# A change to a kernel

A Trainium2 kernel in Tile for eight cores. Each change is traced through the code before it is run; then its result is given, and at the end why.

## The inputs

From the reference program:

~~~python
D_MODEL = 1024
BATCH = 1
SEQ = 512
DEPTH = 2
CHUNK = 64
Q_BLOCK = 128
N_MIXERS = 3
D_FF = 2816
EPS = 1e-6
A_HEADS = 8
A_KV_HEADS = 2
A_GROUP = A_HEADS // A_KV_HEADS
A_HEAD_DIM = 128
IDX_HEADS = 8
IDX_DIM = 64
TOPK_MAX = 256
A_SIZES = (A_HEADS * A_HEAD_DIM, A_KV_HEADS * A_HEAD_DIM, A_KV_HEADS * A_HEAD_DIM, IDX_HEADS * IDX_DIM, IDX_DIM, IDX_HEADS)
B_HEADS = 8
B_HEAD_DIM = 128
B_SIZES = (B_HEADS * B_HEAD_DIM, B_HEADS * B_HEAD_DIM, B_HEADS * B_HEAD_DIM, B_HEADS, B_HEADS * B_HEAD_DIM)
C_HEADS = 4
C_KEY_DIM = D_MODEL // 2
C_VAL_DIM = D_MODEL
C_HK = C_KEY_DIM // C_HEADS
C_HV = C_VAL_DIM // C_HEADS
C_GATE_RANK = 16
C_GATE_TAU = 16.0
C_SIZES = (C_KEY_DIM, C_KEY_DIM, C_VAL_DIM, C_VAL_DIM, C_GATE_RANK)
N_A = len(range(0, DEPTH, N_MIXERS))
N_B = len(range(1, DEPTH, N_MIXERS))
N_C = len(range(2, DEPTH, N_MIXERS))
kernel_name = "hybrid_dsa_fox_gla_macaron_adaln"
_drawn_inputs = setup_float32
def setup_float32(seed: int = 0) -> dict:
    key = jax.random.key(0)
    ks = jax.random.split(key, 24)
    nrm = lambda k, shape, s: jax.random.normal(k, shape, jnp.float32) * s
    D = D_MODEL
    return {
        "x": nrm(ks[0], (BATCH, SEQ, D), 1.0),
        "c": nrm(ks[1], (BATCH, D), 1.0),
        "mod_w": nrm(ks[2], (DEPTH, D, 9 * D), 0.5 * D ** -0.5),
        "mod_b": nrm(ks[3], (DEPTH, 9 * D), 0.02),
        "ffn1_w_gu": nrm(ks[4], (DEPTH, D, 2 * D_FF), D ** -0.5),
        "ffn1_w_down": nrm(ks[5], (DEPTH, D_FF, D), D_FF ** -0.5),
        "ffn2_w_gu": nrm(ks[6], (DEPTH, D, 2 * D_FF), D ** -0.5),
        "ffn2_w_down": nrm(ks[7], (DEPTH, D_FF, D), D_FF ** -0.5),
        "post_gain": 1.0 + nrm(ks[8], (DEPTH, D), 0.02),
        "dsa_w_in": nrm(ks[9], (N_A, D, sum(A_SIZES)), D ** -0.5),
        "dsa_q_gain": 1.0 + nrm(ks[10], (N_A, A_HEAD_DIM), 0.02),
        "dsa_k_gain": 1.0 + nrm(ks[11], (N_A, A_HEAD_DIM), 0.02),
        "dsa_w_out": nrm(ks[12], (N_A, A_HEADS * A_HEAD_DIM, D), (A_HEADS * A_HEAD_DIM) ** -0.5),
        "fox_w_in": nrm(ks[13], (N_B, D, sum(B_SIZES)), D ** -0.5),
        "fox_f_bias": jax.random.uniform(ks[14], (N_B, B_HEADS), jnp.float32, 1.0, 4.0),
        "fox_q_gain": 1.0 + nrm(ks[15], (N_B, B_HEAD_DIM), 0.02),
        "fox_k_gain": 1.0 + nrm(ks[16], (N_B, B_HEAD_DIM), 0.02),
        "fox_w_out": nrm(ks[17], (N_B, B_HEADS * B_HEAD_DIM, D), (B_HEADS * B_HEAD_DIM) ** -0.5),
        "gla_w_in": nrm(ks[18], (N_C, D, sum(C_SIZES)), D ** -0.5),
        "gla_w_gate_up": nrm(ks[19], (N_C, C_GATE_RANK, C_KEY_DIM), C_GATE_RANK ** -0.5),
        "gla_b_gate": nrm(ks[20], (N_C, C_KEY_DIM), 0.1),
        "gla_o_gain": 1.0 + nrm(ks[21], (N_C, C_HV), 0.02),
        "gla_w_out": nrm(ks[22], (N_C, C_VAL_DIM, D), C_VAL_DIM ** -0.5),
    }
def setup_float32(seed=0):
    import zlib
    import numpy as np
    out = dict(_drawn_inputs(seed))
    spreads = {}
    factors = {'dsa_q_gain': 8.0, 'dsa_k_gain': 8.0, 'fox_q_gain': 21.596, 'fox_k_gain': 8.0}
    for name, (base, spread) in spreads.items():
        noise = np.random.default_rng([zlib.crc32(name.encode()), seed]).standard_normal(out[name].shape)
        drawn = base * np.exp(spread * noise) if base else spread * noise
        out[name] = __import__('jax').numpy.asarray(drawn.astype(out[name].dtype))
    for name, factor in factors.items():
        out[name] = (out[name] * factor).astype(out[name].dtype)
    return out
def setup_inputs():
    return {k: jnp.asarray(v).astype(jnp.bfloat16) for k, v in setup_float32(0).items()}
~~~

## The kernel

This version passes the check below.

~~~python
import numpy as np
import ml_dtypes
import concourse.bass as bass
from concourse import mybir
AX = ("core_a", "core_b", "hbm")
RG = [list(range(8))]
F32 = mybir.dt.float32
F16 = mybir.dt.float16
BF = mybir.dt.bfloat16
ACT = mybir.ActivationFunctionType
ALU = mybir.AluOpType
AXX = mybir.AxisListType.X
EPS = 1e-6
NEG = -1e30
def input_shard_spec():
    return {
        "ffn1_w_down": (None, AX, None),
        "ffn2_w_down": (None, AX, None),
    }
def kernel(tc, ins, outs):
    nc = tc.nc
    out = outs[0]
    pid = nc.sync.partition_id()
    c_id = nc.inline_tensor(np.eye(128, dtype=np.float32).astype(ml_dtypes.bfloat16), name="c_id")
    tri = (np.arange(384)[None, :] >= np.arange(128)[:, None]).astype(ml_dtypes.bfloat16)
    c_tri = nc.inline_tensor(tri, name="c_tri")
    cm = np.where(np.arange(128)[None, :] <= np.arange(128)[:, None], 0.0, NEG).astype(ml_dtypes.bfloat16)
    c_cm = nc.inline_tensor(cm, name="c_cm")
    am = np.zeros((8, 32, 2, 512), np.float32)
    for c in range(8):
        for h in range(2):
            for t in range(32):
                tok = 256 * h + 32 * c + t
                am[c, t, h] = np.where(np.arange(512) < (tok // 64 + 1) * 64, 0.0, NEG)
    c_am = nc.inline_tensor(am.reshape(256, 1024).astype(ml_dtypes.bfloat16), name="c_am")
    ee = np.zeros((32, 4, 128), np.float32)
    for j in range(4):
        for i in range(32):
            ee[i, j, 32 * j + i] = 1.0
    c_ee = nc.inline_tensor(ee.reshape(32, 512).astype(ml_dtypes.bfloat16), name="c_ee")
    ii = np.zeros((128, 32), np.float32)
    ii[np.arange(128), np.arange(128) % 32] = 1.0
    c_ii = nc.inline_tensor(ii, name="c_ii")
    with tc.sbuf_pool(name="wt", bufs=1) as wt, \
            tc.sbuf_pool(name="st", bufs=1) as st, tc.sbuf_pool(name="wk", bufs=2) as wk, \
            tc.psum_pool(name="ps", bufs=2) as ps:
        nc.scalar.preload_act_table_set("natural_log_exp_and_others")
        epsc = st.tile([128, 1], F32, name="epsc")
        nc.vector.memset(epsc[:], EPS)
        rows = st.tile([32, 128], BF, name="rows")
        nc.vector.memset(rows[:], 0.0)
        nc.scalar.dma_start(out=rows[0:8, :], in_=ins["c"][0].rearrange("(k p) -> k p", p=128))
        ident_b = st.tile([128, 128], BF, name="ident_b")
        nc.scalar.dma_start(out=ident_b[:], in_=c_id[:, :])
        nc.scalar.dma_start(out=rows[8:24, :], in_=ins["post_gain"][:, :].rearrange("l (k p) -> (l k) p", p=128))
        for i, nm in enumerate(["dsa_q_gain", "dsa_k_gain", "fox_q_gain", "fox_k_gain"]):
            nc.scalar.dma_start(out=rows[24 + i:25 + i, :], in_=ins[nm][0:1, :])
        xr = st.tile([64, 1024], BF, name="xr")
        for h in range(2):
            nc.sync.dma_start(out=xr[32 * h:32 * h + 32, :], in_=ins["x"][0][bass.ds(pid * 32 + 256 * h, 32), :])
        chain = []
        def load(dst, src, free=False, **kw):
            d = nc.sync.dma_start(out=dst, in_=src, **kw)
            if not free:
                if len(chain) >= 2:
                    tc.add_manual_dep(d.ins, chain[-2].ins.name,
                                      mybir.DependencyInfo(mybir.DependencyClass.Sync, mybir.DependencyReason.DATA),
                                      reason="bounded loads in flight")
                chain.append(d)
        mod_groups = [(0, 0, 3), (0, 24, 6), (1, 0, 9)]
        mod_t, mod_b = [], []
        def mod_load(gi):
            layer, t0, T = mod_groups[gi]
            t = wt.tile([128, 8, T * 128], BF, name=f"modw{gi}", tag=("sh8", "sh12", "sh18")[gi])
            src = ins["mod_w"][layer].rearrange("(k p) f -> p k f", p=128)
            n = (1, 2, 4)[gi]
            for i in range(n):
                ks = slice(8 // n * i, 8 // n * (i + 1))
                load(t[:, ks], src[:, ks, bass.ds(pid * (T * 128) + t0 * 128, T * 128)], free=gi == 0)
            b = st.tile([1, T * 128], BF, name=f"modb{gi}")
            load(b[:], ins["mod_b"][layer:layer + 1, bass.ds(pid * (T * 128) + t0 * 128, T * 128)], free=gi == 0)
            mod_t.append(t)
            mod_b.append(b)
        ffn_w = {}
        def ffn_load(layer, which):
            g = wt.tile([128, 8, 352], BF, name=f"wg{layer}{which}", tag="wg", bufs=3)
            u = wt.tile([128, 8, 352], BF, name=f"wu{layer}{which}", tag="wu", bufs=3)
            d = wt.tile([128, 3, 1024], BF, name=f"wd{layer}{which}", tag="wd", bufs=3)
            src = ins[f"ffn{which}_w_gu"][layer].rearrange("(k p) f -> p k f", p=128)
            load(g[:], src[:, :, bass.ds(pid * 352, 352)])
            load(u[:], src[:, :, bass.ds(pid * 352 + 2816, 352)])
            sd = ins[f"ffn{which}_w_down"][layer]
            load(d[:, 0:2, :], sd[0:256, :].rearrange("(k p) d -> p k d", p=128))
            load(d[:96, 2, :], sd[256:352, :])
            ffn_w[(layer, which)] = (g, u, d)
        mod_load(0)
        ffn_load(0, 1)
        din = ins["dsa_w_in"][0].rearrange("(k p) f -> p k f", p=128)
        widx = wt.tile([128, 8, 584], BF, name="widx", tag="sh12")
        wiw = st.tile([128, 8, 8], BF, name="wiw")
        for i in range(2):
            load(widx[:, 4 * i:4 * i + 4], din[:, 4 * i:4 * i + 4, 1536:2120])
        wdup = wt.tile([128, 8, 9, 2, 64], BF, name="wdup", tag="sh18")
        for cp in range(2):
            nc.vector.tensor_copy(wdup[:, :, :, cp, :], widx[:, :, 0:576].rearrange("p k (h d) -> p k h d", d=64))
        nc.vector.tensor_copy(wiw[:], widx[:, :, 576:584])
        mod_load(1)
        am_b = st.tile([32, 2, 512], BF, name="am_b")
        load(am_b[:], c_am[bass.ds(pid * 32, 32), :].rearrange("p (h n) -> p h n", h=2))
        ii_f = st.tile([128, 32], F32, name="ii_f")
        load(ii_f[:], c_ii[:, :])
        wqkv = wt.tile([128, 3, 8, 128], BF, name="wqkv", tag="sh8")
        kv = nc.sync.snap((pid >> 2) * 128)
        load(wqkv[:, 0], din[:, :, bass.ds(pid * 128, 128)])
        load(wqkv[:, 1], din[:, :, bass.ds(kv + 1024, 128)])
        load(wqkv[:, 2], din[:, :, bass.ds(kv + 1280, 128)])
        ee_b = st.tile([32, 512], BF, name="ee_b")
        load(ee_b[:], c_ee[:, :])
        wo0 = wt.tile([128, 1, 1024], BF, name="wo0")
        load(wo0[:, 0], ins["dsa_w_out"][0][bass.ds(pid * 128, 128), :])
        ffn_load(0, 2)
        ffn_load(1, 1)
        mod_load(2)
        tri_b = st.tile([128, 384], BF, name="tri_b")
        load(tri_b[:], c_tri[:, :])
        cm_b = st.tile([128, 128], BF, name="cm_b")
        load(cm_b[:], c_cm[:, :])
        fin = ins["fox_w_in"][0].rearrange("(k p) f -> p k f", p=128)
        wf = wt.tile([128, 4, 8, 128], BF, name="wf", tag="sh8")
        for i, o in enumerate((2048, 1024, 0, 3080)):
            load(wf[:, i], fin[:, :, bass.ds(pid * 128 + o, 128)])
        wff = st.tile([128, 8], BF, name="wff")
        load(wff[:].unsqueeze(2), fin[:, :, bass.ds(pid + 3072, 1)], allow_slow_non_contiguous=True)
        fb = st.tile([128, 1], BF, name="fb")
        load(fb[:], ins["fox_f_bias"][0:1, bass.ds(pid, 1)].to_broadcast([128, 1]))
        wo1 = wt.tile([128, 1, 1024], BF, name="wo1")
        load(wo1[:, 0], ins["fox_w_out"][0][bass.ds(pid * 128, 128), :])
        ffn_load(1, 2)
        ident = st.tile([128, 128], F16, name="ident")
        nc.vector.tensor_copy(ident[:], ident_b[:])
        ones_d = st.tile([128, 128], BF, name="ones_d")
        nc.vector.memset(ones_d[:], 1.0 / 1024)
        ones_h = st.tile([128, 128], BF, name="ones_h")
        nc.vector.memset(ones_h[:], 1.0 / 128)
        ones_64 = st.tile([128, 128], F16, name="ones_64")
        nc.vector.memset(ones_64[:], 1.0 / 64)
        one2 = st.tile([1, 2], F16, name="one2")
        nc.vector.memset(one2[:], 0.0)
        nc.vector.memset(one2[:, 0:1], 1.0)
        one1 = st.tile([1, 1], F32, name="one1")
        nc.vector.memset(one1[:], 1.0)
        PB = {"a": 4, "b": 2, "c": 2}
        def pt(shape, dt=F32, tag="a"):
            return ps.tile(shape, dt, name="ps_" + tag, tag=tag, bufs=PB[tag])
        cps = pt([128, 32], BF, "b")
        nc.tensor.transpose(cps[:, 0:8], rows[0:8], ident_b[0:8, 0:8])
        ccol = st.tile([128, 8], F32, name="ccol")
        nc.vector.tensor_copy(ccol[:], cps[:, 0:8])
        condf = st.tile([128, 8], F32, name="condf")
        nc.vector.tensor_scalar(condf[:], ccol[:], -40.0, None, ALU.max)
        nc.scalar.activation(condf[:], condf[:], ACT.Exp, scale=-1.0)
        nc.vector.tensor_scalar(condf[:], condf[:], 1.0, None, ALU.add)
        nc.vector.reciprocal(condf[:], condf[:])
        nc.vector.tensor_tensor(condf[:], ccol[:], condf[:], ALU.mult)
        cond = st.tile([128, 8, 2], F16, name="cond")
        nc.vector.tensor_copy(cond[:, :, 0], condf[:])
        nc.vector.tensor_tensor(cond[:, :, 1], condf[:], cond[:, :, 0], ALU.subtract)
        cps2 = pt([128, 32], BF, "b")
        nc.tensor.transpose(cps2[:], rows[:], ident_b[0:32, 0:32])
        cols = st.tile([128, 32], F32, name="cols")
        nc.vector.tensor_copy(cols[:], cps2[:])
        qgs = st.tile([128, 2], F32, name="qgs")
        nc.vector.tensor_scalar(qgs[:, 0:1], cols[:, 24:25], 128 ** -0.5, None, ALU.mult)
        nc.vector.tensor_scalar(qgs[:, 1:2], cols[:, 26:27], 128 ** -0.5, None, ALU.mult)
        xs = [st.tile([128, 8, 32], F32, name=f"xs{h}") for h in range(2)]
        xps = pt([128, 8, 64], BF, "b")
        for dt in range(8):
            nc.tensor.transpose(xps[:, dt, :], xr[:, 128 * dt:128 * dt + 128], ident_b[0:64, 0:64])
        for h in range(2):
            nc.vector.tensor_copy(xs[h][:], xps[:, :, 32 * h:32 * h + 32])
        def allgather(dst, src, stream=None):
            with tc.collective(replica_groups=RG, shared_outs=[dst], sems=1, stream=stream) as cc:
                n = cc.remote_dma_broadcast_einops(dst, src, remote_sem=cc.sems[0], repeat="R p f -> S p R f")
                cc.wait_inc(cc.sems[0], n, acquire=[dst])
        def alltoall(dst, src, stream=None):
            with tc.collective(replica_groups=RG, shared_outs=[dst], sems=1, stream=stream) as cc:
                n = cc.remote_dma_broadcast_einops(dst, src, remote_sem=cc.sems[0], rearrange="R p S f -> S p R f")
                cc.wait_inc(cc.sems[0], n, acquire=[dst])
        mods = [[st.tile([128, 8], F32, name=f"mods{l}{j}") for j in range(9)] for l in range(2)]
        def mod_compute(gi):
            layer, t0, T = mod_groups[gi]
            p = pt([128, T, 2], F32, "b")
            for t in range(T):
                for k in range(8):
                    nc.tensor.matmul(p[:, t, :], mod_t[gi][:, k, 128 * t:128 * t + 128], cond[:, k, :],
                                     start=(k == 0), stop=False)
                nc.tensor.matmul(p[:, t, :], mod_b[gi][:, 128 * t:128 * t + 128], one2[:], start=False, stop=True)
            psb = wk.tile([128, T, 2], F32, name="modsb")
            nc.vector.tensor_copy(psb[:], p[:])
            o = wk.tile([128, T], F32, name=f"modo{gi}")
            nc.vector.tensor_tensor(o[:], psb[:, :, 0], psb[:, :, 1], ALU.add)
            g = st.tile([128, 8, T], F32, name=f"modg{gi}")
            allgather(g[:], o[:], "m")
            gf = g[:].rearrange("p r t -> p (r t)")
            for j in range(t0 // 8, (t0 + 8 * T) // 8):
                s = gf[:, 8 * j - t0:8 * j - t0 + 8]
                m = mods[layer][j]
                if j in (1, 4, 7):
                    nc.vector.tensor_scalar(m[:], s, 1.0, None, ALU.add)
                elif j in (2, 8):
                    nc.vector.tensor_scalar(m[:], s, 0.5, None, ALU.mult)
                else:
                    nc.vector.tensor_copy(m[:], s)
        def mcol(layer, j, dt):
            return mods[layer][j][:, dt:dt + 1]
        def mvec(layer, j):
            return mods[layer][j][:].unsqueeze(2).to_broadcast([128, 8, 32])
        def rstd(src):
            sq = wk.tile([128, 8, 32], BF, name="sq")
            nc.scalar.activation(sq[:], src, ACT.Square)
            ms = pt([128, 32], F32, "b")
            for dt in range(8):
                nc.tensor.matmul(ms[:], ones_d[:], sq[:, dt, :], start=(dt == 0), stop=(dt == 7))
            r = wk.tile([128, 32], F32, name="rstd")
            rq = wk.tile([128, 32], F32, name="rq")
            nc.scalar.activation(rq[:], ms[:], ACT.Ln, bias=epsc[:])
            nc.scalar.activation(r[:], rq[:], ACT.Exp, scale=-0.5)
            return r
        def bc_r(r):
            return r[:].unsqueeze(1).to_broadcast([128, 8, 32])
        def norm_mod(layer, j, h, split=False):
            r = rstd(xs[h][:])
            t = wk.tile([128, 8, 32], F32, name="nt")
            nc.vector.tensor_tensor(t[:], xs[h][:], mvec(layer, j + 1), ALU.mult)
            t2 = wk.tile([128, 8, 32], F32, name="nt2")
            nc.vector.tensor_tensor(t2[:], t[:], bc_r(r), ALU.mult)
            hown = wk.tile([128, 8, 32], F16, name="hown")
            lo = None
            if not split:
                nc.vector.tensor_tensor(hown[:], t2[:], mvec(layer, j), ALU.add)
            else:
                hf = wk.tile([128, 8, 32], F32, name="hf", bufs=1)
                lo = wk.tile([128, 8, 32], F16, name="hlo")
                nc.vector.tensor_tensor(hf[:], t2[:], mvec(layer, j), ALU.add)
                nc.vector.tensor_copy(hown[:], hf[:])
                nc.vector.tensor_tensor(lo[:], hf[:], hown[:], ALU.subtract)
            G = wk.tile([128, 8, 256], F16, name="G", bufs=4)
            allgather(G[:], hown[:].rearrange("p a b -> p (a b)"), h)
            return G, hown, lo
        def gview(G, dt):
            return G[:].rearrange("p r (a b) -> p r a b", a=8)[:, :, dt, :]
        def rb(ap):
            return ap.rearrange("p (r b) -> p r b", r=8)
        def logistic(dst, src, m):
            nc.scalar.activation(dst, src, ACT.Exp, scale=-1.0)
            nc.scalar.activation(dst, dst, ACT.Ln, bias=1.0)
            nc.scalar.activation(dst, dst, ACT.Exp, scale=-1.0)
        def down_rs(layer, j_gate, h, d, rhs):
            send = wk.tile([128, 8, 8, 32], F16, name="send")
            for dt in range(8):
                p = pt([128, 256], F32, "a")
                for ft, (a, m) in enumerate(rhs):
                    nc.tensor.matmul(p[:], d[:m, ft, 128 * dt:128 * dt + 128], a,
                                     start=(ft == 0), stop=(ft == len(rhs) - 1))
                dst = send[:, :, dt, :]
                src = p[:].rearrange("p (s b) -> p s b", s=8)
                if dt % 2 == 0:
                    nc.scalar.activation(dst, src, ACT.Copy, scale=mcol(layer, j_gate, dt))
                else:
                    nc.vector.tensor_scalar(dst, src, mcol(layer, j_gate, dt), None, ALU.mult)
            recv = wk.tile([128, 8, 256], F16, name="recv", bufs=2)
            alltoall(recv[:], send[:].rearrange("p s a b -> p s (a b)"), h)
            acc = pt([128, 256], F32, "c")
            for r in range(8):
                nc.tensor.matmul(acc[:], ident[:], recv[:, r, :], start=(r == 0), stop=(r == 7))
            xv = xs[h][:].rearrange("p a b -> p (a b)")
            nc.vector.tensor_tensor(xv, xv, acc[:], ALU.add)
        def ffn(layer, which, h, G, j_gate):
            g, u, d = ffn_w[(layer, which)]
            rhs = []
            for ft in range(3):
                m = 128 if ft < 2 else 96
                aT = wk.tile([128, 256], F16, name=f"aT{ft}")
                p = pt([128, 2, 256], F32, "a")
                for w_i, w in enumerate((g, u)):
                    for k in range(8):
                        nc.tensor.matmul(rb(p[:m, w_i, :]), w[:, k, 128 * ft:128 * ft + m], gview(G, k),
                                         start=(k == 0), stop=(k == 7))
                gx = wk.tile([128, 256], F32, name="gx")
                nc.vector.tensor_scalar(gx[:m], p[:m, 0, :], -40.0, None, ALU.max)
                s = wk.tile([128, 256], F32, name="silu")
                logistic(s[:m], gx[:m], m)
                w2 = wk.tile([128, 256], F32, name="gu")
                nc.vector.tensor_tensor(w2[:m], gx[:m], p[:m, 1, :], ALU.mult)
                nc.vector.tensor_tensor(aT[:m, :], w2[:m], s[:m], ALU.mult)
                rhs.append((aT[:m, :], m))
            down_rs(layer, j_gate, h, d, rhs)
        def proj(w, G):
            p = pt([128, 256], F32, "a")
            for k in range(8):
                nc.tensor.matmul(rb(p[:]), w[:, k, :], gview(G, k), start=(k == 0), stop=(k == 7))
            return p
        def headnorm(p, gain, o):
            sq = wk.tile([128, 256], BF, name="hsq")
            nc.scalar.activation(sq[:], p[:], ACT.Square)
            ms = pt([128, 256], F32, "a")
            nc.tensor.matmul(ms[:], ones_h[:], sq[:], start=True, stop=True)
            r = wk.tile([128, 256], F32, name="hr")
            nc.scalar.activation(r[:], ms[:], ACT.Ln, bias=epsc[:])
            nc.scalar.activation(r[:], r[:], ACT.Exp, scale=-0.5)
            nc.vector.scalar_tensor_tensor(o, p[:], gain, r[:], ALU.mult, ALU.mult)
        def vproj(w, G, h):
            p = proj(w, G)
            vf = wk.tile([128, 256], F16, name="vf")
            nc.scalar.copy(vf[:], p[:])
            vp = pt([128, 2, 128], F16, "b")
            for b in range(2):
                nc.tensor.transpose(vp[:, b, :], vf[:, 128 * b:128 * b + 128], ident[:])
            vT = st.tile([128, 2, 128], F16, name=f"vT{h}")
            nc.vector.tensor_copy(vT[:], vp[:])
            return vT
        def qk(S, qn, kn, b, n):
            nc.tensor.matmul(S[:, 0:n], qn[:, 128 * b:128 * b + 128], kn[:, 0:n], start=True, stop=False)
        def softmax_pv(i, S, vTs, oT):
            n = 128 * (i + 1)
            nm = wk.tile([128, 1], F32, name="nm")
            nc.vector.tensor_reduce(nm[:], S[:, 0:n], AXX, ALU.max, negate=True)
            P = wk.tile([128, 512], F16, name="P")
            sm = wk.tile([128, 1], F32, name="sm")
            nc.scalar.activation(P[:, 0:n], S[:, 0:n], ACT.Exp, bias=nm[:], accum_out=sm[:])
            rs = wk.tile([128, 1], F32, name="rs")
            nc.vector.reciprocal(rs[:], sm[:])
            dg = wk.tile([128, 128], F16, name="dg")
            nc.vector.tensor_scalar(dg[:], ident[:], rs[:], None, ALU.mult)
            pp = pt([128, 4, 128], F32, "a")
            for kt in range(i + 1):
                nc.tensor.matmul(pp[:, kt, :], P[:, 128 * kt:128 * kt + 128], dg[:], start=True, stop=True)
            PT = wk.tile([128, 4, 128], F16, name="PT")
            nc.vector.tensor_copy(PT[:, 0:i + 1, :], pp[:, 0:i + 1, :])
            for kt in range(i + 1):
                nc.tensor.matmul(oT[:, 128 * (i % 2):128 * (i % 2) + 128], vTs[kt // 2][:, kt % 2, :], PT[:, kt, :], start=(kt == 0), stop=(kt == i))
        kn0 = st.tile([128, 512], F16, name="kn0")
        D = {"KK": [], "vT": [], "qn": {}, "MB": {}, "G": {}}
        def dsa_index(h):
            nk = 256 * (h + 1)
            G, hi, lo = norm_mod(0, 3, h, split=True)
            D["G"][h] = G
            hl = wk.tile([128, 8, 2, 32], F16, name="hl", bufs=1)
            nc.vector.tensor_copy(hl[:, :, 0, :], hi[:])
            nc.vector.tensor_copy(hl[:, :, 1, :], lo[:])
            kp = pt([128, 2, 32], F32, "b")
            for k in range(8):
                nc.tensor.matmul(kp[:].rearrange("p a b -> p (a b)"), wdup[:, k, 8].rearrange("p a b -> p (a b)"), hl[:, k].rearrange("p a b -> p (a b)"), start=(k == 0), stop=(k == 7))
            kf = wk.tile([128, 32], F32, name="kf")
            nc.vector.tensor_copy(kf[:], kp[:, 1, :])
            nc.vector.tensor_tensor(kf[:], kf[:], kp[:, 0, :], ALU.add)
            kk = wk.tile([128, 2, 32], F16, name="kk")
            nc.vector.tensor_copy(kk[:, 0, :], kf[:])
            nc.vector.tensor_tensor(kk[:, 1, :], kf[:], kk[:, 0, :], ALU.subtract)
            KK = st.tile([128, 8, 64], F16, name=f"KK{h}")
            allgather(KK[:], kk[:].rearrange("p a b -> p (a b)"), h)
            D["KK"].append(KK)
            qp = pt([128, 8, 2, 32], F32, "a")
            for hd in range(8):
                for k in range(8):
                    nc.tensor.matmul(qp[:, hd].rearrange("p a b -> p (a b)"), wdup[:, k, hd].rearrange("p a b -> p (a b)"), hl[:, k].rearrange("p a b -> p (a b)"), start=(k == 0), stop=(k == 7))
            qf = wk.tile([128, 8, 32], F32, name="qf", bufs=1)
            nc.scalar.copy(qf[:], qp[:, :, 1, :])
            nc.vector.tensor_tensor(qf[:], qf[:], qp[:, :, 0, :], ALU.add)
            iq = wk.tile([128, 8, 32], F16, name="iq")
            nc.vector.tensor_copy(iq[:], qf[:])
            nc.vector.tensor_tensor(iq[64:128], qf[64:128], iq[64:128], ALU.subtract)
            wps = pt([128, 2], F32, "b")
            for q in range(4):
                n = 0
                for k in range(8):
                    for s in (hi, lo):
                        nc.tensor.matmul(wps[32 * q:32 * q + 32, :], s[:, k, :],
                                         wiw[:, k].rearrange("p (g t) -> p g t", t=4)[:, :, q],
                                         start=(n == 0), stop=(n == 15))
                        n += 1
            iw = wk.tile([128, 2], F32, name="iw")
            nc.vector.tensor_scalar(iw[:], wps[:], 8 ** -0.5 * 64 ** -0.5, None, ALU.mult)
            sp = pt([32, 512], F32, "a")
            for g in range(2):
                dp = pt([128, 512], F32, "a")
                for kh in range(h + 1):
                    kview = D["KK"][kh][:].rearrange("p r (z b) -> p r z b", z=2)
                    for z in range(2):
                        nc.tensor.matmul(rb(dp[:, 256 * kh:256 * kh + 256]), iq[:, 4 * g:4 * g + 4, :].rearrange("p a b -> p (a b)"),
                                         kview[:, :, z, :], start=(z == 0), stop=(z == 1))
                rl = wk.tile([128, 512], F32, name="rl")
                nc.vector.tensor_scalar(rl[:, 0:nk], dp[:, 0:nk], 0.0, iw[:, g:g + 1], ALU.max, ALU.mult)
                nc.tensor.matmul(sp[:, 0:nk], ii_f[:], rl[:, 0:nk], start=(g == 0), stop=(g == 1))
            work = [wk.tile([32, 512], F32, name=f"tk{i}", bufs=1) for i in range(2)]
            nc.vector.tensor_tensor(work[0][:, 0:nk], sp[:, 0:nk], am_b[:, h, 0:nk], ALU.add)
            cur = 0
            for it in range(16):
                m8 = wk.tile([32, 8], F32, name="m8")
                nc.vector.max(m8[:], work[cur][:, 0:nk])
                nc.vector.match_replace(work[1 - cur][:, 0:nk], m8[:], work[cur][:, 0:nk], -3e38)
                cur = 1 - cur
            bias = wk.tile([32, 512], BF, name="tkbias", bufs=1)
            t = wk.tile([32, 512], F32, name="rl")
            nc.vector.tensor_scalar(t[:, 0:nk], work[cur][:, 0:nk], -2e38, NEG, ALU.is_gt, ALU.mult)
            nc.vector.tensor_tensor(bias[:, 0:nk], t[:, 0:nk], am_b[:, h, 0:nk], ALU.min)
            MB = wk.tile([32, 8, nk], BF, name=f"MB{h}", bufs=1)
            allgather(MB[:], bias[:, 0:nk], h)
            D["MB"][h] = MB
        def dsa_proj(h):
            G = D["G"][h]
            D["qn"][h] = st.tile([128, 256], F16, name=f"qn{h}")
            headnorm(proj(wqkv[:, 0], G), qgs[:, 0:1], D["qn"][h][:])
            headnorm(proj(wqkv[:, 1], G), cols[:, 25:26], kn0[:, 256 * h:256 * h + 256])
            D["vT"].append(vproj(wqkv[:, 2], G, h))
        def dsa_attn(h):
            MB = D["MB"][h]
            oT = pt([128, 256], F32, "c")
            for b in range(2):
                i = 2 * h + b
                n = 128 * (i + 1)
                S = pt([128, 512], F32, "a")
                qk(S, D["qn"][h], kn0, b, n)
                for j in range(4):
                    nc.tensor.matmul(S[:, 0:n], ee_b[:, 128 * j:128 * j + 128], MB[:, 4 * b + j, 0:n], start=False, stop=(j == 3))
                softmax_pv(i, S, D["vT"], oT)
            o = wk.tile([128, 256], F16, name="o")
            nc.vector.tensor_copy(o[:], oT[:])
            down_rs(0, 5, h, wo0, [(o[:], 128)])
        kn1 = st.tile([128, 512], F16, name="kn1")
        ncum = st.tile([128, 512], F16, name="ncum")
        X = {"vT": [], "nh": []}
        def fox(h):
            G, _, _ = norm_mod(1, 3, h)
            zp = pt([1, 256], F32, "b")
            for k in range(8):
                nc.tensor.matmul(rb(zp[:]), wff[:, k:k + 1], gview(G, k), start=(k == 0), stop=(k == 7))
            zr = wk.tile([1, 256], F32, name="zr", bufs=1)
            nc.scalar.copy(zr[:], zp[:])
            zt = pt([128, 2], F32, "b")
            for b in range(2):
                nc.tensor.matmul(zt[:, b:b + 1], zr[:, 128 * b:128 * b + 128], one1[:], start=True, stop=True)
            qn = st.tile([128, 256], F16, name=f"qn{h}")
            headnorm(proj(wf[:, 2], G), qgs[:, 1:2], qn[:])
            headnorm(proj(wf[:, 1], G), cols[:, 27:28], kn1[:, 256 * h:256 * h + 256])
            z = wk.tile([128, 2], F32, name="fz")
            nc.vector.tensor_tensor(z[:], zt[:], fb[:].to_broadcast([128, 2]), ALU.add)
            a = wk.tile([128, 2], F32, name="fa")
            nc.vector.scalar_tensor_tensor(a[:], z[:], -1.0, z[:], ALU.mult, ALU.max)
            nc.scalar.activation(a[:], a[:], ACT.Exp, scale=-1.0)
            nc.scalar.activation(a[:], a[:], ACT.Ln, bias=1.0)
            nc.vector.tensor_scalar(z[:], z[:], 0.0, None, ALU.min)
            nlf = wk.tile([128, 2], F32, name="nlf")
            nc.vector.tensor_tensor(nlf[:], a[:], z[:], ALU.subtract)
            nh = st.tile([128, 2, 2], F16, name=f"nh{h}")
            nc.vector.tensor_copy(nh[:, 0, :], nlf[:])
            nc.vector.tensor_tensor(nh[:, 1, :], nlf[:], nh[:, 0, :], ALU.subtract)
            X["nh"].append(nh)
            cp = pt([128, 256], F32, "b")
            terms = [(X["nh"][0], tt, slice(0, 256), slice(128, 384)) for tt in range(2)] if h else []
            terms += [(nh, 0, slice(0, 256), slice(0, 256)), (nh, 1, slice(128, 256), slice(0, 128))]
            for ti, (src, tt, oc, tcs) in enumerate(terms):
                for s in range(2):
                    nc.tensor.matmul(cp[:, oc], src[:, s, tt:tt + 1].to_broadcast([128, 128]), tri_b[:, tcs],
                                     start=(ti == 0 and s == 0), stop=(ti == len(terms) - 1 and s == 1))
            nv = ncum[:, 256 * h:256 * h + 256]
            nc.vector.tensor_copy(nv, cp[:])
            nc.vector.tensor_tensor(nv[64:128], cp[64:128], nv[64:128], ALU.subtract)
            X["vT"].append(vproj(wf[:, 0], G, h))
            pg = proj(wf[:, 3], G)
            sg = wk.tile([128, 256], F32, name="sg")
            nc.vector.tensor_scalar(sg[:], pg[:], -40.0, None, ALU.max)
            logistic(sg[:], sg[:], 128)
            oT = pt([128, 256], F32, "c")
            for b in range(2):
                i = 2 * h + b
                n = 128 * (i + 1)
                S = pt([128, 512], F32, "a")
                qk(S, qn, kn1, b, n)
                nc.tensor.matmul(S[:, 0:n], ones_64[:], ncum[:, 0:n], start=False, stop=False)
                nc.tensor.matmul(S[:, n - 128:n], ident_b[:], cm_b[:], start=False, stop=True)
                softmax_pv(i, S, X["vT"], oT)
            o = wk.tile([128, 256], F16, name="o")
            nc.vector.tensor_tensor(o[:], oT[:], sg[:], ALU.mult)
            down_rs(1, 5, h, wo1, [(o[:], 128)])
        def post(layer, h):
            r = rstd(xs[h][:])
            pg = cols[:, 8 + 8 * layer:16 + 8 * layer].unsqueeze(2).to_broadcast([128, 8, 32])
            t = wk.tile([128, 8, 32], F32, name="nt")
            nc.vector.tensor_tensor(t[:], xs[h][:], pg, ALU.mult)
            dst = xs[h] if layer == 0 else wk.tile([128, 8, 32], BF, name="xb")
            nc.vector.tensor_tensor(dst[:], t[:], bc_r(r), ALU.mult)
            return dst
        def final(h):
            xb = post(1, h)
            op = pt([32, 8, 128], BF, "b")
            for dt in range(8):
                nc.tensor.transpose(op[:, dt, :], xb[:, dt], ident_b[:])
            ob = wk.tile([32, 1024], BF, name="ob", bufs=1)
            nc.vector.tensor_copy(ob[:], op[:].rearrange("p a b -> p (a b)"))
            full = wt.tile([32, 8, 1024], BF, name="full", tag="sh18")
            allgather(full[:], ob[:], h)
            nc.sync.dma_start(out=out[0, 256 * h:256 * h + 256, :].rearrange("(r i) d -> i r d", r=8), in_=full[:])
        g = {}
        def n(layer, j, h):
            g[h] = norm_mod(layer, j, h)[0]
        mod_compute(0)
        n(0, 0, 0)
        n(0, 0, 1)
        ga, gb = g[0], g[1]
        ffn(0, 1, 0, ga, 2)
        mod_compute(1)
        dsa_index(0)
        ffn(0, 1, 1, gb, 2)
        dsa_proj(0)
        dsa_attn(0)
        n(0, 6, 0)
        dsa_index(1)
        dsa_proj(1)
        ffn(0, 2, 0, g[0], 8)
        mod_compute(2)
        post(0, 0)
        n(1, 0, 0)
        dsa_attn(1)
        n(0, 6, 1)
        ffn(1, 1, 0, g[0], 2)
        ffn(0, 2, 1, g[1], 8)
        post(0, 1)
        n(1, 0, 1)
        fox(0)
        ffn(1, 1, 1, g[1], 2)
        n(1, 6, 0)
        fox(1)
        ffn(1, 2, 0, g[0], 8)
        n(1, 6, 1)
        final(0)
        ffn(1, 2, 1, g[1], 8)
        final(1)
~~~

## The check

Each version is built for the chip and then run in the instruction-level simulator with its race detector on. The run must end, and the outputs must be finite and agree with the reference within bounds. A version can fail by a data race, a semaphore race, a deadlock, NaN or inf, wrong values, a read of memory that it has not written, or a refusal by the build. The simulator fills memory that was never written with NaN and refuses most reads of bytes that still belong to an earlier tile. Tile gives a tile its slot at its first write; tiles of one tag take their slots in the order in which the code first writes them, while other ready work may be reordered; a deadlock over slots is found when the kernel is built.

## Change 1, to the kernel above

~~~diff
--- before.py
+++ after.py
@@ -83,9 +83,9 @@
             mod_b.append(b)
         ffn_w = {}
         def ffn_load(layer, which):
-            g = wt.tile([128, 8, 352], BF, name=f"wg{layer}{which}", tag="wg", bufs=3)
-            u = wt.tile([128, 8, 352], BF, name=f"wu{layer}{which}", tag="wu", bufs=3)
-            d = wt.tile([128, 3, 1024], BF, name=f"wd{layer}{which}", tag="wd", bufs=3)
+            g = wt.tile([128, 8, 352], BF, name=f"wg{layer}{which}", tag="wg", bufs=2)
+            u = wt.tile([128, 8, 352], BF, name=f"wu{layer}{which}", tag="wu", bufs=2)
+            d = wt.tile([128, 3, 1024], BF, name=f"wd{layer}{which}", tag="wd", bufs=2)
             src = ins[f"ffn{which}_w_gu"][layer].rearrange("(k p) f -> p k f", p=128)
             load(g[:], src[:, :, bass.ds(pid * 352, 352)])
             load(u[:], src[:, :, bass.ds(pid * 352 + 2816, 352)])
@@ -96,14 +96,11 @@
         mod_load(0)
         ffn_load(0, 1)
         din = ins["dsa_w_in"][0].rearrange("(k p) f -> p k f", p=128)
-        widx = wt.tile([128, 8, 584], BF, name="widx", tag="sh12")
+        widx = wt.tile([128, 8, 584], BF, name="widx")
         wiw = st.tile([128, 8, 8], BF, name="wiw")
         for i in range(2):
             load(widx[:, 4 * i:4 * i + 4], din[:, 4 * i:4 * i + 4, 1536:2120])
         wdup = wt.tile([128, 8, 9, 2, 64], BF, name="wdup", tag="sh18")
-        for cp in range(2):
-            nc.vector.tensor_copy(wdup[:, :, :, cp, :], widx[:, :, 0:576].rearrange("p k (h d) -> p k h d", d=64))
-        nc.vector.tensor_copy(wiw[:], widx[:, :, 576:584])
         mod_load(1)
         am_b = st.tile([32, 2, 512], BF, name="am_b")
         load(am_b[:], c_am[bass.ds(pid * 32, 32), :].rearrange("p (h n) -> p h n", h=2))
@@ -228,6 +225,7 @@
             return r
         def bc_r(r):
             return r[:].unsqueeze(1).to_broadcast([128, 8, 32])
+        last = {}
         def norm_mod(layer, j, h, split=False):
             r = rstd(xs[h][:])
             t = wk.tile([128, 8, 32], F32, name="nt")
@@ -237,14 +235,14 @@
             hown = wk.tile([128, 8, 32], F16, name="hown")
             lo = None
             if not split:
-                nc.vector.tensor_tensor(hown[:], t2[:], mvec(layer, j), ALU.add)
+                last["norm"] = nc.vector.tensor_tensor(hown[:], t2[:], mvec(layer, j), ALU.add)
             else:
                 hf = wk.tile([128, 8, 32], F32, name="hf", bufs=1)
                 lo = wk.tile([128, 8, 32], F16, name="hlo")
                 nc.vector.tensor_tensor(hf[:], t2[:], mvec(layer, j), ALU.add)
                 nc.vector.tensor_copy(hown[:], hf[:])
                 nc.vector.tensor_tensor(lo[:], hf[:], hown[:], ALU.subtract)
-            G = wk.tile([128, 8, 256], F16, name="G", bufs=4)
+            G = wk.tile([128, 8, 256], F16, name="G", bufs=5)
             allgather(G[:], hown[:].rearrange("p a b -> p (a b)"), h)
             return G, hown, lo
         def gview(G, dt):
@@ -339,13 +337,22 @@
             nc.vector.tensor_copy(PT[:, 0:i + 1, :], pp[:, 0:i + 1, :])
             for kt in range(i + 1):
                 nc.tensor.matmul(oT[:, 128 * (i % 2):128 * (i % 2) + 128], vTs[kt // 2][:, kt % 2, :], PT[:, kt, :], start=(kt == 0), stop=(kt == i))
+        def dup_index_weights(after):
+            for cp in range(2):
+                d = nc.vector.tensor_copy(wdup[:, :, :, cp, :], widx[:, :, 0:576].rearrange("p k (h d) -> p k h d", d=64))
+                tc.add_manual_dep(d.ins, after.ins.name,
+                                  mybir.DependencyInfo(mybir.DependencyClass.NoSync, mybir.DependencyReason.DATA),
+                                  reason="after the first norm")
+            d = nc.vector.tensor_copy(wiw[:], widx[:, :, 576:584])
+            tc.add_manual_dep(d.ins, after.ins.name,
+                              mybir.DependencyInfo(mybir.DependencyClass.NoSync, mybir.DependencyReason.DATA),
+                              reason="after the first norm")
         kn0 = st.tile([128, 512], F16, name="kn0")
-        D = {"KK": [], "vT": [], "qn": {}, "MB": {}, "G": {}}
-        def dsa_index(h):
-            nk = 256 * (h + 1)
+        D = {"KK": {}, "hl": {}, "iq": {}, "vT": {}, "qn": {}, "MB": {}, "G": {}}
+        def dsa_norm(h):
             G, hi, lo = norm_mod(0, 3, h, split=True)
             D["G"][h] = G
-            hl = wk.tile([128, 8, 2, 32], F16, name="hl", bufs=1)
+            hl = wk.tile([128, 8, 2, 32], F16, name="hl")
             nc.vector.tensor_copy(hl[:, :, 0, :], hi[:])
             nc.vector.tensor_copy(hl[:, :, 1, :], lo[:])
             kp = pt([128, 2, 32], F32, "b")
@@ -359,7 +366,10 @@
             nc.vector.tensor_tensor(kk[:, 1, :], kf[:], kk[:, 0, :], ALU.subtract)
             KK = st.tile([128, 8, 64], F16, name=f"KK{h}")
             allgather(KK[:], kk[:].rearrange("p a b -> p (a b)"), h)
-            D["KK"].append(KK)
+            D["KK"][h] = KK
+            D["hl"][h] = (hl, hi, lo)
+        def dsa_query(h):
+            hl, hi, lo = D["hl"][h]
             qp = pt([128, 8, 2, 32], F32, "a")
             for hd in range(8):
                 for k in range(8):
@@ -381,6 +391,10 @@
                         n += 1
             iw = wk.tile([128, 2], F32, name="iw")
             nc.vector.tensor_scalar(iw[:], wps[:], 8 ** -0.5 * 64 ** -0.5, None, ALU.mult)
+            D["iq"][h] = (iq, iw)
+        def dsa_select(h):
+            nk = 256 * (h + 1)
+            iq, iw = D["iq"][h]
             sp = pt([32, 512], F32, "a")
             for g in range(2):
                 dp = pt([128, 512], F32, "a")
@@ -412,7 +426,7 @@
             D["qn"][h] = st.tile([128, 256], F16, name=f"qn{h}")
             headnorm(proj(wqkv[:, 0], G), qgs[:, 0:1], D["qn"][h][:])
             headnorm(proj(wqkv[:, 1], G), cols[:, 25:26], kn0[:, 256 * h:256 * h + 256])
-            D["vT"].append(vproj(wqkv[:, 2], G, h))
+            D["vT"][h] = vproj(wqkv[:, 2], G, h)
         def dsa_attn(h):
             MB = D["MB"][h]
             oT = pt([128, 256], F32, "c")
@@ -429,9 +443,11 @@
             down_rs(0, 5, h, wo0, [(o[:], 128)])
         kn1 = st.tile([128, 512], F16, name="kn1")
         ncum = st.tile([128, 512], F16, name="ncum")
-        X = {"vT": [], "nh": []}
-        def fox(h):
-            G, _, _ = norm_mod(1, 3, h)
+        X = {"vT": {}, "nh": {}, "G": {}, "sg": {}, "qn": {}}
+        def fox_norm(h):
+            X["G"][h] = norm_mod(1, 3, h)[0]
+        def fox_proj(h):
+            G = X["G"][h]
             zp = pt([1, 256], F32, "b")
             for k in range(8):
                 nc.tensor.matmul(rb(zp[:]), wff[:, k:k + 1], gview(G, k), start=(k == 0), stop=(k == 7))
@@ -455,7 +471,7 @@
             nh = st.tile([128, 2, 2], F16, name=f"nh{h}")
             nc.vector.tensor_copy(nh[:, 0, :], nlf[:])
             nc.vector.tensor_tensor(nh[:, 1, :], nlf[:], nh[:, 0, :], ALU.subtract)
-            X["nh"].append(nh)
+            X["nh"][h] = nh
             cp = pt([128, 256], F32, "b")
             terms = [(X["nh"][0], tt, slice(0, 256), slice(128, 384)) for tt in range(2)] if h else []
             terms += [(nh, 0, slice(0, 256), slice(0, 256)), (nh, 1, slice(128, 256), slice(0, 128))]
@@ -466,11 +482,15 @@
             nv = ncum[:, 256 * h:256 * h + 256]
             nc.vector.tensor_copy(nv, cp[:])
             nc.vector.tensor_tensor(nv[64:128], cp[64:128], nv[64:128], ALU.subtract)
-            X["vT"].append(vproj(wf[:, 0], G, h))
+            X["vT"][h] = vproj(wf[:, 0], G, h)
             pg = proj(wf[:, 3], G)
             sg = wk.tile([128, 256], F32, name="sg")
             nc.vector.tensor_scalar(sg[:], pg[:], -40.0, None, ALU.max)
             logistic(sg[:], sg[:], 128)
+            X["sg"][h] = sg
+            X["qn"][h] = qn
+        def fox_attn(h):
+            sg, qn = X["sg"][h], X["qn"][h]
             oT = pt([128, 256], F32, "c")
             for b in range(2):
                 i = 2 * h + b
@@ -505,34 +525,46 @@
         def n(layer, j, h):
             g[h] = norm_mod(layer, j, h)[0]
         mod_compute(0)
-        n(0, 0, 0)
-        n(0, 0, 1)
-        ga, gb = g[0], g[1]
-        ffn(0, 1, 0, ga, 2)
+        for h in range(2):
+            n(0, 0, h)
+        dup_index_weights(last["norm"])
+        g1 = dict(g)
+        ffn(0, 1, 0, g1[0], 2)
         mod_compute(1)
-        dsa_index(0)
-        ffn(0, 1, 1, gb, 2)
+        dsa_norm(0)
+        ffn(0, 1, 1, g1[1], 2)
+        dsa_query(0)
+        dsa_select(0)
+        dsa_norm(1)
         dsa_proj(0)
+        dsa_query(1)
+        dsa_select(1)
+        dsa_proj(1)
         dsa_attn(0)
         n(0, 6, 0)
-        dsa_index(1)
-        dsa_proj(1)
-        ffn(0, 2, 0, g[0], 8)
-        mod_compute(2)
-        post(0, 0)
-        n(1, 0, 0)
         dsa_attn(1)
         n(0, 6, 1)
-        ffn(1, 1, 0, g[0], 2)
-        ffn(0, 2, 1, g[1], 8)
+        g1 = dict(g)
+        ffn(0, 2, 0, g1[0], 8)
+        post(0, 0)
+        mod_compute(2)
+        n(1, 0, 0)
+        ffn(0, 2, 1, g1[1], 8)
         post(0, 1)
         n(1, 0, 1)
-        fox(0)
-        ffn(1, 1, 1, g[1], 2)
+        g1 = dict(g)
+        ffn(1, 1, 0, g1[0], 2)
+        fox_norm(0)
+        ffn(1, 1, 1, g1[1], 2)
+        fox_proj(0)
+        fox_norm(1)
+        fox_proj(1)
+        fox_attn(0)
         n(1, 6, 0)
-        fox(1)
-        ffn(1, 2, 0, g[0], 8)
+        fox_attn(1)
         n(1, 6, 1)
+        g1 = dict(g)
+        ffn(1, 2, 0, g1[0], 8)
         final(0)
-        ffn(1, 2, 1, g[1], 8)
+        ffn(1, 2, 1, g1[1], 8)
         final(1)
~~~

### Trace

1. The diff, in order.
 - `ffn_load`: tags `wg`, `wu`, `wd` go from `bufs=3` to `bufs=2`.
 - `widx` leaves tag `sh12` for a tag of its own; the three copies that write `wdup` and `wiw` leave the load section.
 - `last["norm"]` records the vector instruction that writes `hown`; `G` goes from 4 to 5 bufs.
 - New `dup_index_weights(after)` writes `wdup` (tag `sh18`) and `wiw`, with NoSync edges to `after`.
 - `dsa_index` is split into `dsa_norm`, `dsa_query`, `dsa_select`; `hl` goes from 1 to 2 bufs; `KK` and `vT` become dicts.
 - `fox` is split into `fox_norm`, `fox_proj`, `fox_attn`, with `X` as dicts.
 - The main sequence is reordered.

2. Two FFN weight slots. The loads come in the order (0,1), (0,2), (1,1), (1,2). `ffn_load(1, 1)` writes `wg` as the third tile, so it needs the slot of (0,1), free after `ffn(0, 1, 1, g1[1], 2)`. Can the sync queue then block something which that ffn needs? Loads behind it are `mod_load(2)`, `tri_b`, `cm_b`, `wf`, `wff`, `fb`, `wo1` and (1,2). `ffn(0, 1, 1)` reads `wg01`, `wu01`, `wd01`, `G`, `mods[0][2]` and PSUM tags `a` and `c`; none of those loads feeds it. (1,2) is last and waits for (0,2), read by `ffn(0, 2, 1)`, whose inputs were all loaded earlier. Taken alone, two slots are enough.

3. Space. Per partition, `wg`, `wu` and `wd` each lose one slot: 8·352·2 = 5632, 5632, and 3·1024·2 = 6144, so 17408 bytes are freed. Added: `widx` 8·584·2 = 9344, one `G` 8·256·2 = 4096, one `hl` 8·2·32·2 = 1024, in all 14464. The sum falls.

4. `widx` and `sh12`. `modw1` is now alone in `sh12`, so its load no longer waits for the copies out of `widx`. `widx` has its own bytes and is read only in `dup_index_weights`, after its two loads. Dependencies on the tile order those reads.

5. `wdup` and `sh18`. The tag has `wt`'s single buf. Its tiles are `wdup` (8·9·2·64·2 = 18432 bytes), `modw2` (`T` = 9, 8·1152·2 = 18432 bytes) and `full`. A tile takes its slot at its first write, in the order of the code's writes. Which write comes first now?
 - Before the change, the copies into `wdup` stood ahead of `mod_load(1)`, so `wdup` came first, `modw2` second, `full` last.
 - After it, the line `wdup = wt.tile([128, 8, 9, 2, 64], BF, name="wdup", tag="sh18")` writes nothing. `mod_load(2)` then issues four `load(t[:, ks], ...)` calls into `modw2`. The first write of `wdup` is in `dup_index_weights(last["norm"])`, called after `mod_compute(0)` and both first norms, far below `mod_load(2)`.
 So the order is `modw2`, then `wdup`, then `full`.

6. When does `modw2` leave the slot? Its readers are the matmuls in `mod_compute(2)`: `nc.tensor.matmul(p[:, t, :], mod_t[gi][:, k, ...], cond[:, k, :], ...)`, for t = 0 to 8 and k = 0 to 7. The copies into `wdup` must wait until the last of these. Could `mod_compute(2)` be pulled forward, since its data (`cond`, `modw2`, `modb2`) does not depend on attention? It writes `p = pt([128, T, 2], F32, "b")`, a tile of PSUM tag `b` with two bufs, which takes its turn among the `b` tiles.

7. The turns of tag `b`. After `mod_compute(1)`, the code writes: `ms` of `dsa_norm(0)`, `kp` of `dsa_norm(0)`, `wps` of `dsa_query(0)`, `ms` and `kp` of `dsa_norm(1)`, then `vp`, `wps`, `vp`, further `ms`, and only then `p` of `mod_compute(2)`. The first write of `kp` is `nc.tensor.matmul(kp[:]..., wdup[:, k, 8]..., hl[:, k]..., start=(k == 0), ...)`, whose stationary operand is `wdup`. So `p` cannot be first written before `kp` has been, and `kp` cannot be written before `wdup` has been.

8. The circle then is:
 - the copy into `wdup` waits for the `sh18` slot held by `modw2`;
 - `modw2` is released after the matmuls of `mod_compute(2)`;
 - those need a `b` slot, whose turn follows `kp` of `dsa_norm(0)`;
 - `kp`'s matmul reads `wdup`.
 Is there a second `sh18` slot that opens it? The pool is `tc.sbuf_pool(name="wt", bufs=1)` and neither `sh18` call passes `bufs`. Can `modw2`'s load be held back until `wdup` is done? Its own requirements are the chain of earlier loads and, through `ffn_load(1, 1)`, the end of `ffn(0, 1, 1)`; but the order within the tag is that of the writes, so `wdup` still comes behind it. Nothing opens the circle.

9. The manual edges. `last["norm"]` is the `hown` add of `n(0, 0, 1)`, on the vector engine like the copies. It depends on `mods[0][0]` and `xs[1]`, not on `wdup`. These edges add no circle of their own.

10. The splits. `D["KK"][kh]` for kh = 0, 1 is set by `dsa_norm(0)` and `dsa_norm(1)` before `dsa_select(1)`. `hl`, `hown`, `hlo`, `iq` and `iw` have two bufs for two halves. `dsa_attn(0)` runs `kt // 2` = 0 only, and `vT[0]` exists; `dsa_attn(1)` comes after `dsa_proj(1)`. `X["nh"][0]` is written by `fox_proj(0)` before `fox_proj(1)` reads it, and `sg` has two bufs for its two live halves.

11. `G` with five bufs. The sequence starts n(0,0,0), n(0,0,1), dsa 0, dsa 1, n(0,6,0); the sixth, n(0,6,1), takes the slot of n(0,0,0), last read in `ffn(0, 1, 0)`. This closes. `mod_compute(2)` still precedes `n(1, 0, 0)`, so `mods[1]` is written before its reads.

12. Weighing. The regrouped phases, the dicts and the space hold. The moved copies turn round the order of `wdup` and `modw2` in the one slot of `sh18`, and the PSUM turns of tag `b` close the loop on every schedule. The forecast is a deadlock over slots, found while the kernel is built, before any value is computed.

Verdict before the run: it deadlocks (chance of passing: 5 in 100).

### Result

The version deadlocked.

~~~text
concourse.bass_interp.DeadlockException: Deadlock detected!
Tile wdup_139 (needed by I-362, InstTensorCopy from kernel.py::342) is waiting for a slot of tag 'sh18' of pool 'wt' (bufs=1); all of that tag's slots are held by modw2_171.
Tile wf_182 (needed by I-183, InstDMACopy from kernel.py::63) is waiting for a slot of tag 'sh8' of pool 'wt' (bufs=1); all of that tag's slots are held by wqkv_149.
If the tiles on a line above must be live at the same time, raise bufs= for their tag or give some of them another tag.
Core 0, ins I-184, InstDMACopy from kernel.py::63 deadlocked waiting for instruction I-183, InstDMACopy from kernel.py::63 to start in instruction I-184
Core 0, ins I-185, InstDMACopy from kernel.py::63 deadlocked waiting for instruction I-183, InstDMACopy from kernel.py::63 to complete in instruction I-185
Core 0, ins I-192, InstDMACopy from kernel.py::63 deadlocked waiting for instruction I-188, InstDMACopy from kernels/tile_own_a77fad48
~~~

## Trying a fix

Steps 5 to 8 found this fault: `wdup_139`, first written by the moved copies (I-362), waits for the one `sh18` slot held by `modw2_171`. A repair must write `wdup` before `mod_load(2)`; a small memset there keeps the delayed copies and needs no second 18432-byte slot.

~~~diff
--- before.py
+++ after.py
@@ -102,4 +102,5 @@
             load(widx[:, 4 * i:4 * i + 4], din[:, 4 * i:4 * i + 4, 1536:2120])
         wdup = wt.tile([128, 8, 9, 2, 64], BF, name="wdup", tag="sh18")
+        nc.vector.memset(wdup[:, 0, 0, 0, :], 0.0)
         mod_load(1)
         am_b = st.tile([32, 2, 512], BF, name="am_b")
~~~

The memset makes the order `wdup`, `modw2`, `full`. The copies overwrite its bytes, and for its slot `modw2` waits only for the last `wdup` matmul, in `dsa_query(1)`, which needs no load from `mod_load(2)` onward. `wf` gets `sh8` after `dsa_proj(1)`. The patch adds no bytes. What remains is a hidden fault in the reordered phases or their collectives; the turns of `G` and of PSUM `b` appear to close, so passing is likely. Chance of passing: 77 in 100.

The patched version passed the check.

The pass confirms that writing `wdup` ahead of `mod_load(2)` opens the circle and that the reordered phases hold in the simulator; the patched version was not run on a chip. The patch cures the fault. It keeps the whole change and gives up only that `modw2` could load before `wdup` is last read, which the single `sh18` slot excludes anyway. The try says that a repair must write `wdup` before `mod_load(2)`; that is too strict. A second `sh18` slot, or a tag of its own for `wdup` or `modw2`, would also break this circle, as the message suggests, at the cost of 18432 more bytes per partition; whether they fit was not tried. Putting the copies back in the load section would break it too, but would take back the delay of the copies.

## Why change 1 failed

The rule comes from the check's statement: tiles of one tag take slots in the order in which the code first writes them, and the call that makes a tile claims nothing. In the kernel before the change, the copies into `wdup` stood in the load section ahead of `mod_load(2)`. That order protected the slot, because the last readers of `wdup` come before `mod_compute(2)` in the code.

On a chip. The build stops while the instructions are being ordered, so no program exists and nothing reaches a chip.

The trace in hindsight. Steps 5 to 8 decided it. The message confirms the order within the tag; the link through PSUM tag `b` is not named there but follows from the code. Step 2 does not mention that `wf` waits in `sh8` for `wqkv`, which the message shows. That wait is likely a consequence, since the patched version leaves it in place and passes. The trace named no second fault, and the run showed none. The patched version keeps two FFN slots, five `G` buffers and the split phases, so what steps 2, 3, 10 and 11 concluded holds for it.

To carry over. When a tile's first write is moved later, list every tile of its tag in the order of first writes, not of `tile()` calls, and check that no later-needed tile now takes the slot while its own release depends on the moved tile.
